# A change to a kernel

A Trainium2 kernel in raw Bass. Each change is traced through the code before it is run; then its result is given, and at the end why.

## The inputs

From the reference program:

~~~python
D_MODEL = 1024
BATCH = 1
SEQ = 1024
DEPTH = 1
DEC_BATCH = 8
DEC_SEQ = 4
PAST_LEN = 8192
PAGE_SIZE = 128
D_MIX = D_MODEL
D_CONV = D_MIX // 2
D_LRU = D_MIX - D_CONV
CONV_GROUPS = 8
LRU_HEADS = 8
LRU_HEAD_DIM = D_LRU // LRU_HEADS
CONV_WIDTH = 31
LRU_CONV_WIDTH = 4
LRU_C = 8.0
D_FF = 2816
D_PLE = 256
D_IN = 2 * D_CONV + 2 * D_LRU
EPS = 1e-6
FFN_RES_WEIGHT = 0.5
kernel_name = "hymba_conformer_rglru_macaron_step"
~~~

The reference program's inputs, by name, type and shape:

~~~text
x_prompt: float32 [1, 1024, 1024]
x_sample: float32 [8, 4, 1024]
cache_conv: float32 [1, 8, 30, 512]
state_lru_conv: float32 [1, 8, 3, 512]
state_lru_h: float32 [1, 8, 512]
p_prompt: float32 [1, 1, 1024, 256]
p_sample: float32 [1, 8, 4, 256]
ffn1_pre_g: float32 [1, 1024]
ffn1_post_g: float32 [1, 1024]
ffn1_w_gu: float32 [1, 1024, 5632]
ffn1_w_down: float32 [1, 2816, 1024]
mix_pre_g: float32 [1, 1024]
mix_post_g: float32 [1, 1024]
w_in: float32 [1, 1024, 2048]
conv_w: float32 [1, 31, 512]
conv_b: float32 [1, 512]
conv_norm_g: float32 [1, 512]
lru_conv_w: float32 [1, 4, 512]
lru_conv_b: float32 [1, 512]
lru_wa: float32 [1, 8, 64, 64]
lru_ba: float32 [1, 512]
lru_wx: float32 [1, 8, 64, 64]
lru_bx: float32 [1, 512]
lru_lambda: float32 [1, 512]
w_out: float32 [1, 1024, 1024]
ffn2_pre_g: float32 [1, 1024]
ffn2_post_g: float32 [1, 1024]
ffn2_w_gu: float32 [1, 1024, 5632]
ffn2_w_down: float32 [1, 2816, 1024]
ple_norm_g: float32 [1, 1024]
ple_w_gate: float32 [1, 1024, 1024]
ple_w_proj: float32 [1, 256, 1024]
ple_post_g: float32 [1, 1024]
~~~

## The kernel

This version passes the check below. Parts that the changes do not touch are left out, as marked.

~~~python
from contextlib import ExitStack
import concourse.bass as bass
from concourse import mybir
F32 = mybir.dt.float32
F32R = mybir.dt.float32r
ALU = mybir.AluOpType
ACT = mybir.ActivationFunctionType
P = 128
D = 1024
KT = D // P
FF = 2816
NJ = 4
PLE = 256
PT = PLE // P
SEQ, NB, DEC = 1024, 8, 4
TOK = SEQ + NB * DEC
NC = 3
C = TOK // NC
LAST = SEQ - 2 * C
CW, LW = 31, 4
CH, LH = CW - 1, LW - 1
BLK = 32
NBLK = 2 * NB + 1 + SEQ // BLK
NOUT = NBLK - 1
CG = 8
CSLOT = BLK // CG
EPS = 1e-6
G = 2
NI = FF // P // G
WIDE = 256
HALF = KT * WIDE // 2
PAIRS = KT // 2
SQ = 3
BANKS = 6
# ... lines 35 to 43 left out
OUT_UNITS = ((0, 1, 2, 3), (2, 3, 4, 5), (4, 5, 6, 7))
def out_tiles(c):
    return [2 * (n % 4) + t for n in OUT_UNITS[c] for t in range(2)]
PLE_SEQ = [(c, n) for c in range(NC) for n in OUT_UNITS[c]]
def ring_plan():
    at, n = {}, 0
    def put(*key):
        nonlocal n
        at[key if len(key) > 1 else key[0]] = n
        n += 1
    def put_ple(c, v, ts):
        for t in ts:
            put("ple", c, v % 4, t)
# ... lines 57 to 84 left out
    for c in range(NC):
        for m in out_tiles(c):
            put("wout", c, m)
    at["ffn", 1] = n
    n += NI * STEP
    for u in PLE_SEQ[:2]:
        put_ple(*u, (0, 1))
    for c in range(NC):
        for k in range(PT):
# ... lines 94 to 109 stand in the diff
         + [("conv", c, NJ) for c in range(NC)]
         + [(n, c, KT) for c in range(NC) for n in ("post2", "pre3")]
         + [(n, c, KT) for c in range(NC) for n in ("post3", "pre4")]
         + [("post4", c, KT) for c in range(NC)])
NORM = {(n, c): i for i, (n, c, _) in enumerate(NORMS)}
TILES = [t for _, _, t in NORMS]
BEHIND = [i for i, (n, _, _) in enumerate(NORMS) if not n.startswith("pre")]
SQ0 = [sum(TILES[:i]) for i in range(len(TILES) + 1)]
ADD0 = [sum(t - 1 for t in TILES[:i]) for i in range(len(TILES) + 1)]
CHAIN = list(range(len(NORMS)))
CHAIN[NORM["pre3", 0]], CHAIN[NORM["post2", 1]] = NORM["post2", 1], NORM["pre3", 0]
POS = {i: n for n, i in enumerate(CHAIN)}
PAIR_SLOTS = ((0, 1), (2, 3, 4), (5, 6, 7), (8, 9, 10), (11, 12, 13), (14, 15))
def aux_plan():
    at, n = {}, 0
# ... lines 125 to 132 stand in the diff
        for t in slots:
            at["conv", t] = n
            n += 1
# ... lines 136 to 139 left out
    for i in CHAIN[first:]:
        norm(i)
    return at
RING, RING_N = ring_plan()
AUX = aux_plan()
WIDE0 = {"ffn1": 0, "mix": 2 * NI, "ffn2": 2 * NI + 16, "ple": 4 * NI + 16}
N_WIDE = WIDE0["ple"] + 8
# ... lines 147 to 169 left out
def cols(c):
    return slice(C * c, C * c + C)
def build(nc, a, out):
    ctx = ExitStack()
    with ctx:
        base = (nc.sbuf_base + 63) // 64 * 64
        at = [base]
        def place(name, shape, dt=F32, offset=None):
            size = 4
            for s in shape[1:]:
                size *= s
            if offset is None:
                offset = at[0]
                at[0] += (size + 31) // 32 * 32
            t = nc.alloc_sbuf_tensor_at(name, [P] + list(shape[1:]), dt, offset=offset)
            return t, offset, offset + (size + 31) // 32 * 32
        def tile(name, shape, dt=F32):
            return place(name, shape, dt)[0]
        x_hi = tile("x_hi", [P, KT, TOK], F32R)
        x_lo = tile("x_lo", [P, KT, TOK], F32R)
        w_hi = [tile(f"w_hi{s}", [P, KT * WIDE], F32R) for s in range(2)]
        w_lo = [tile(f"w_lo{s}", [P, KT * WIDE], F32R) for s in range(2)]
        raw = tile("raw", [P, KT * WIDE])
        rstd_pre = tile("rstd_pre", [P, TOK])
        rstd_post, norm_at, _ = place("rstd_post", [P, 2, C])
# ... lines 195 to 201 stand in the diff
        eps_t = tile("eps_t", [P, 1])
        sp = tile("sp", [P, 8, NJ])
        st_out = tile("st_out", [P, NJ, 36])
        pool0 = at[0]
        acc = tile("acc", [P, KT, TOK])
        a_hi = tile("a_hi", [P, G, TOK], F32R)
        a_lo = tile("a_lo", [P, G, TOK], F32R)
        wd_hi, wd_at, _ = place("wd_hi", [P, G * D], F32R)
        wd_lo = tile("wd_lo", [P, G * D], F32R)
        tmp_g, tmp_at, _ = place("tmp_g", [P, 2, C])
# ... lines 212 to 214 left out
        rawd, rawd_at, _ = place("rawd", [P, G * D])
        ffn_end = at[0]
        x_in = place("x_in", [P, 3 * NC - 1, D], offset=pool0)[0]
        x_in8 = place("x_in8", [P, 1, D], offset=wd_at + 4096)[0]
# ... lines 219 to 225 stand in the diff
        row = 4 * TOK
        gt_size = 4 * NBLK * BLK
        gt_last, _, e = place("gt_last", [P, NBLK, BLK], offset=g_at)
        gsrc = [place(f"gsrc{b}", [P, SEQ + NB * BLK], offset=g_at + gt_size * b)[0] for b in range(2)]
        conv_mid = place("conv_mid", [P, TOK], offset=g_at + gt_size)[0]
        even_at = g_at + gt_size + 4 * (SEQ + NB * BLK)
        gt_even, _, mix_end = place("gt_even", [P, NBLK, BLK], offset=even_at)
        gt_odd, _, eo = place("gt_odd", [P, NBLK, BLK], offset=yl_at + 6 * row)
        assert eo <= g_at
        assert max(ffn_end, mix_end) <= nc.sbuf_usable_end, (ffn_end, mix_end, nc.sbuf_usable_end)
        zt, _, e = place("zt", [P, SEQ // BLK + NB, BLK], offset=norm_at)
        assert e <= sq_at
        zs = place("zs", [P, NB, BLK], offset=sq_at)[0]
        rev, _, e = place("rev", [P, NJ, 4 * BLK], offset=norm_at)
# ... lines 240 to 242 left out
        hs = place("hs", [P, NJ, TOK], offset=yl_at + 4 * row)[0]
        gate_raw = place("gate_raw", [P, 2, NJ, P], offset=yl_at + 2 * row)[0]
        ux_p, _, e = place("ux_p", [P, 2, LH + C], offset=yh_at)
        ux_s, _, e = place("ux_s", [P, 2, NB, LH + DEC], offset=e)
        lru_q = place("lru_q", [P, 2, C], offset=e)[0]
        xc_hi, _, e = place("xc_hi", [P, 2, C], F32R, offset=e)
        lru_a = place("lru_a", [P, 2, C], offset=e)[0]
        xc_lo, _, e = place("xc_lo", [P, 2, C], F32R, offset=e)
        gw_hi, _, e = place("gw_hi", [P, 2, NJ, P], F32R, offset=e)
        gw_lo, _, e = place("gw_lo", [P, 2, NJ, P], F32R, offset=e)
        xc, _, e = place("xc", [P, 2, C], offset=e)
        lru_r, _, e = place("lru_r", [P, 2, C], offset=e)
        lru_i, _, e = place("lru_i", [P, 2, C], offset=e)
        toep_first, _, e = place("toep_first", [P, CG, 2, P], offset=e)
        assert e <= yl_at
        glu = place("glu", [P, 2, C], offset=yl_at + 4 * row)[0]
        oc, _, e = place("oc", [P, KT, C], offset=g_at)
        st_stage, _, e = place("st_stage", [P, NJ * P], offset=e)
        ge, _, e = place("ge", [P, 2, C], offset=e)
        assert e <= mix_end
        toep_dram = nc.dram_tensor("toeplitz", (NJ * P, 2, BLK, BLK), F32, kind="Internal").ap()
        ps = ctx.enter_context(nc.psum_tensor("ps", [P, BANKS, 512], F32))
        ps_aux = ctx.enter_context(nc.psum_tensor("ps_aux", [P, 2, 512], F32))
        def f32(t):
            return t.bitcast(F32)
        def oc_tile(c, m, n=1):
            return oc[:, m:m + n, :] if c == 0 else acc[:, m:m + n, cols(c - 1)]
        def acc_tile(c, m, n=1):
# ... lines 271 to 276 stand in the diff
                return rstd_pre[:, cols(c)]
            return rstd_post[:, BEHIND.index(i) % 2, :]
        def vec(name, k):
            return params[:, ROW[name] + k:ROW[name] + k + 1]
# ... lines 281 to 288 left out
        def sem(name):
            return ctx.enter_context(nc.semaphore(name))
# ... lines 291 to 293 left out
        psum_full = sem("psum_full")
        psum_free = sem("psum_free")
# ... lines 296 to 299 left out
        wide_lo = sem("wide_lo")
# ... lines 301 to 310 left out
        root_done = sem("root_done")
        spread_out = sem("spread_out")
# ... lines 313 to 348 left out
        conv_out = [sem(f"conv_out{j}") for j in range(NJ)]
        states_out = sem("states_out")
        p_read = sem("p_read")
# ... lines 352 to 358 stand in the diff
        down_src = [a[f"ffn{f}_w_down"][0].rearrange("(i t p) n -> i p t n", t=G, p=P)
                    for f in (1, 2)]
        win_src = a["w_in"][0].rearrange("(k p) (u n) -> u p k n", p=P, n=WIDE)
# ... lines 362 to 399 left out
        def load_x(eng, c):
            for q in range(3):
                n, r0 = (P, C * c + P * q) if q < 2 else (C - 2 * P, C * c + 2 * P)
# ... lines 403 to 409 left out
        def load_rows(eng, half):
# ... lines 411 to 420 left out
            eng.dma_start(st_rows[NB * LH:NB * LH + NB, :], a["state_lru_h"][0]).then_inc(rows_in, 16)
# ... lines 422 to 426 left out
        def inverse(i):
            b = 4 * (POS[i] % 2)
            return std[:, b:b + 3]
        @block.sync
        def _(sp_eng):
            eng = sp_eng
            def load_wide(v, src=None):
                src = wide_src(v) if src is None else src
                for h in range(2):
                    if not isinstance(v, int) or v > 0:
                        eng.wait_ge(wide_lo, v * 2 + (h - 1))
# ... lines 438 to 444 left out
            def ffn_loads(f):
# ... lines 446 to 450 left out
                    load_down(i + d0, down_src[f][i])
                    load_wide(i * 2 + (v0 + 2), gu_src[f][0, i + 1])
                    load_wide(i * 2 + (v0 + 3), gu_src[f][1, i + 1])
# ... lines 454 to 469 stand in the diff
            load_x(eng, 2)
            load_wide(1)
            ffn_loads(0)
# ... lines 473 to 487 left out
            for g, name in enumerate(("lru_wa", "lru_wx")):
                w = a[name][0].rearrange("(j two) r n -> two r j n", two=2)
                for half in range(2):
                    eng.dma_start(gate_raw[64 * half:64 * half + 64, g, :, 64 * half:64 * half + 64],
                                  w[half]).then_inc(gate_in, 16)
# ... lines 493 to 502 left out
            for dst, r in ((out["lconv_p"][0, 0], 0),
                           (out["lconv_s"][0].rearrange("b w n -> (b w) n"), LH),
                           (out["h_p"][0], LH + NB * LH), (out["h_s"][0], LH + NB * LH + 1)):
                eng.dma_start(dst, st_stage[r:r + dst.shape[0], :]).then_inc(states_out, 16)
# ... lines 507 to 510 left out
            eng.wait_ge(x_lo_done, 3 * PAIRS + PAIRS)
# ... lines 512 to 514 left out
            for c in range(NC):
                for q in range(3):
                    n, r0 = (P, C * c + P * q) if q < 2 else (C - 2 * P, C * c + 2 * P)
                    if c == 2 and q == 2:
                        n = LAST - 2 * P
                        eng.dma_start(p_in[n:n + NB * DEC, 8, :],
                                      a["p_sample"][0].rearrange("b t n -> (b t) n")
                                      ).then_inc(p_read, 16)
                    eng.dma_start(p_in[0:n, 3 * c + q, :], a["p_prompt"][0, 0, r0:r0 + n, :]
# ... lines 524 to 533 stand in the diff
        @block.gpsimd
        def _(eng):
            eng.memset(ident[:, :], 0.0).then_inc(const_ready, 1)
            eng.memset(ones[:, 0:1], 1.0 / (P * KT)).then_inc(const_ready, 1)
            eng.memset(ones[:, 1:2], 1.0 / (P * NJ)).then_inc(const_ready, 1)
# ... lines 539 to 545 stand in the diff
                for q in range(4):
                    n0 = P * j + BLK * q
                    eng.dma_start(gt(j)[BLK * q + 2:BLK * q + BLK, 0:2 * NB:2, :],
                                  a["cache_conv"][0, :, :, n0:n0 + BLK].rearrange("b w n -> w b n")
                                  ).then_inc(cache_in[j % 2], 16)
            def store_states(j):
                eng.wait_ge(gt_done, 2 * j + 2)
                eng.wait_ge(cache_in[j % 2], 64 * (j // 2 + 1))
                for q in range(4):
                    r0, n0 = BLK * q, P * j + BLK * q
                    eng.dma_start(out["conv_p"][0, 0, :, n0:n0 + BLK],
                                  gt(j)[r0 + 2:r0 + BLK, NBLK - 1, :]).then_inc(conv_out[j], 16)
# ... lines 558 to 560 left out
                    eng.dma_start(out["conv_s"][0, :, CH - DEC:CH, n0:n0 + BLK].rearrange(
                        "b w n -> w b n"), gt(j)[r0:r0 + DEC, 1:2 * NB:2, :]).then_inc(conv_out[j], 16)
            def zero_blocks(j, n):
                eng.memset(gt(j)[:, 0:2 * NB, :], 0.0).then_inc(gt_zero, 1)
                eng.memset(gt(j)[:, 2 * NB, :], 0.0).then_inc(gt_zero, 1)
                eng.wait_ge(gt_zero, 2 * n + 2)
                load_cache(j)
            def inverse_root(name, c):
                i = NORM[name, c]
                if POS[i] > 1:
                    eng.wait_ge(aux_full, AUX["spread", CHAIN[POS[i] - 2]] + 1)
                eng.wait_ge(mean_done, POS[i] + 1)
                eng.tensor_tensor(inverse(i), std[:, 8:11], std[:, 12:15], ALU.pow
                                  ).then_inc(root_done, 1)
# ... lines 575 to 579 left out
            eng.wait_ge(psum_full, RING["ffn", 0] + NI * STEP)
# ... lines 581 to 585 left out
            eng.wait_ge(x_lo_done, 3 * PAIRS)
            eng.wait_ge(sq_done, SQ0[NORM["pre2", 2] + 1])
# ... lines 588 to 602 left out
        def _(eng):
            def bank(n, ncols=C):
                if n >= BANKS:
                    eng.wait_ge(psum_free, n - BANKS + 1)
                return ps[:, n % BANKS, 0:ncols]
            def bank_at(base_n, off):
                eng.wait_ge(psum_free, base_n + (off - BANKS + 1))
# ... lines 610 to 616 left out
            def tile_product(dst, s, t, c, mid=None, xs=(x_hi, x_lo)):
                for k in range(KT):
                    wh, wl = wide(s, k, t)
                    mm = passes(dst, wh, wl, xs[0][:, k, cols(c)], xs[1][:, k, cols(c)],
                                k == 0, k == KT - 1)
                    if k == KT - 1:
                        mm.then_inc(psum_full, 1)
                    if mid:
                        mid(k)
            def start_products(c, ts, mid=None):
                dsts = [bank(RING["first", c, t]) for t in ts]
                for k in range(KT):
                    if c == 0 and k % 4 == 0 and ts[0] != 3:
                        eng.wait_ge(wide_lo, ts[0] + k // 4 + 1)
                    eng.wait_ge(psum_free, RING["xT", c, k] + 1)
                    for dst, t in zip(dsts, ts):
                        wh, wl = wide(t // 2, k, t % 2)
                        mm = passes(dst, wh, wl, x_hi[:, k, cols(c)], x_lo[:, k, cols(c)],
                                    k == 0, k == KT - 1)
                        if k == KT - 1:
                            mm.then_inc(psum_full, 1)
                    if mid:
                        mid(k)
            def norm_sum(name, c):
                i = NORM[name, c]
                n = AUX["norm", i]
                eng.wait_ge(add_done, ADD0[i + 1])
                if i == FIRST:
# ... lines 645 to 650 stand in the diff
                    mm = eng.matmul(ps_aux[:, n % 2, q:q + 1], ssum[:, i % 2, t0:t0 + P],
                                    scale, start=True, stop=True)
                mm.then_inc(aux_full, 1)
            def norm_spread(name, c):
                i = NORM[name, c]
                n = AUX["spread", i]
                eng.wait_ge(root_done, POS[i] + 1)
                if i == FIRST:
                    eng.wait_ge(aux_free, LAST_GATED)
                elif i > 0:
                    eng.wait_ge(spread_out, POS[i])
                for q in range(3):
                    w = min(P, C - P * q)
                    mm = eng.matmul(ps_aux[:, n % 2, P * q:P * q + w],
                                    inverse(i)[:, q:q + 1].broadcast_to([P, P]), ident[:, P - w:P],
                                    start=True, stop=True)
                mm.then_inc(aux_full, 1)
            def down_products(f, i, c, ms=range(KT), mid=None):
                Q = NI * NC * G * f
                eng.wait_ge(a_lo_done, i * (NC * G) + (Q + 2 * c + 2))
                for m in ms:
                    off = down_tile(f, i, c, m)
                    bank_at(i * STEP, off)
                    dst = ps[:, off % BANKS, 0:C]
                    for t in range(G):
                        sl = slice(t * D + m * P, t * D + m * P + P)
                        mm = passes(dst, wd_hi[:, sl], wd_lo[:, sl], a_hi[:, t, cols(c)],
                                    a_lo[:, t, cols(c)], t == 0, t == G - 1)
                    mm.then_inc(psum_full, 1)
# ... lines 680 to 690 left out
            def wide_ready(f, i, s):
                eng.wait_ge(wide_lo, i * 4 + (2 * WIDE0[f"ffn{f + 1}"] + 2 * (s + 1)))
# ... lines 693 to 700 left out
            def ffn_first(f, x0, mid):
                for c in range(NC):
                    eng.wait_ge(x_lo_done, x0 + PAIRS * (c + 1))
# ... lines 704 to 734 left out
            def to_features(src, n, c, k):
                dst = bank(n)
                for q in range(3):
                    w = min(P, C - P * q)
                    mm = eng.transpose(dst[:, P * q:P * q + w],
                                       src(3 * c + q)[0:w, k * P:k * P + P], ident[0:w, 0:w])
                mm.then_inc(psum_full, 1)
# ... lines 742 to 749 left out
            dst = bank(RING["params"], 512)
# ... lines 751 to 753 left out
            for j in range(NJ):
                mm = eng.transpose(dst[:, 2 * P + 32 * j:2 * P + 32 * j + 32],
                                   st_rows[0:32, j * P:j * P + P], ident[0:32, 0:32])
            mm.then_inc(psum_full, 1)
# ... lines 758 to 780 left out
            def vg_group(c, ns, mid=None):
                dsts = [bank(RING["vg", c, n]) for n in ns]
                for k in range(KT):
                    if k % 2 == 0:
                        eng.wait_ge(x_lo_done, PAIRS * c + k // 2 + 1)
                    for dst, n in zip(dsts, ns):
                        wh, wl = wide(n // 2, k, n % 2)
                        mm = passes(dst, wh, wl, x_hi[:, k, cols(c)], x_lo[:, k, cols(c)],
                                    k == 0, k == KT - 1)
                        if k == KT - 1:
                            mm.then_inc(psum_full, 1)
# ... lines 792 to 803 left out
            eng.wait_ge(wide_lo, 2 * (WIDE0["mix"] + 1))
            eng.wait_ge(x_lo_done, PAIRS)
            for n in range(4):
                if n == 2:
                    eng.wait_ge(wide_lo, 2 * (WIDE0["mix"] + 2))
# ... lines 809 to 820 left out
            def in_unit(u, behind=None, mid=None):
                eng.wait_ge(wide_lo, 2 * (WIDE0["mix"] + u + 1))
# ... lines 823 to 828 left out
            def conv_slot(t):
# ... lines 830 to 833 left out
                elif t == 1:
                    eng.wait_ge(spread_out, FIRST)
# ... lines 836 to 841 left out
                for cc in range(CG):
                    dst = ps_aux[:, n % 2, cc * NOUT:cc * NOUT + NOUT]
                    for back in range(2):
                        mm = eng.matmul(dst, toep(t)[:, cc, back, :],
                                        gt(j)[:, 1 - back:1 - back + NOUT, CG * s + cc],
                                        start=back == 0, stop=back == 1)
                mm.then_inc(aux_full, 1)
            in_unit(2, mid=lambda c, t, k: (c, t, k) == (0, 0, 1) and norm_spread("pre2", 2))
            in_unit(3)
            for p, slots in enumerate(PAIR_SLOTS):
                u, c = 4 + p // NC, p % NC
                if c == 0:
                    eng.wait_ge(wide_lo, 2 * (WIDE0["mix"] + u + 1))
# ... lines 855 to 871 left out
            eng.wait_ge(psum_free, n - BANKS + 1)
            for j in range(NJ):
                mm = eng.transpose(ps[0:36, n % BANKS, j * P:j * P + P], st_out[:, j, :], ident[:, :])
            mm.then_inc(psum_full, 1)
            in_unit(7, lambda n: gelu_hook(n + 6))
            def out_unit(c, n):
                v = WIDE0["mix"] + 8 + n
                eng.wait_ge(wide_lo, 2 * (v + 1))
# ... lines 880 to 904 left out
            def first_norms(c, t, k):
# ... lines 906 to 913 left out
                if (c, t, k) == (2, 0, 4):
                    norm_sum("pre3", 2)
                if (c, t, k) == (2, 1, 3):
                    norm_spread("pre3", 2)
            ffn_first(1, 3 * PAIRS, first_norms)
            with eng.Fori(1, NI - 1) as i:
                ffn_step(1, i)
            ffn_last(1, "post3", "pre4")
            def p_to_features():
                eng.wait_ge(p_read, 16 * 10)
# ... lines 924 to 935 stand in the diff
                q = n % 4
                for t in range(2):
                    dst = bank(RING["ple", c, q, 2 + t])
                    for k in range(PT):
                        sl = slice(k * D + (2 * q + t) * P, k * D + (2 * q + t) * P + P)
                        mm = passes(dst, wd_hi[:, sl], wd_lo[:, sl], a_hi[:, k, cols(c)],
                                    a_lo[:, k, cols(c)], k == 0, k == PT - 1)
                    mm.then_inc(psum_full, 1)
            def ple_unit(s, mid=None):
# ... lines 945 to 962 stand in the diff
            eng.wait_ge(down_lo, 2 * NI + 1)
            eng.wait_ge(psum_free, RING["pT", 2, 1] + 1)
            ple_proj(*PLE_SEQ[0])
            ple_proj(*PLE_SEQ[1])
            ple_unit(2)
            ple_unit(3)
            def fifth(t, k):
                if (t, k) == (0, 3):
                    norm_sum("pre4", 1)
                if (t, k) == (1, 1):
                    norm_spread("pre4", 1)
                if (t, k) == (1, 7):
                    norm_sum("post3", 2)
            def ninth(t, k):
                if (t, k) == (0, 3):
                    norm_sum("pre4", 2)
                if (t, k) == (1, 1):
                    norm_spread("pre4", 2)
                if (t, k) == (1, 6):
                    norm_sum("post4", 0)
            ple_unit(4, fifth)
# ... lines 984 to 997 stand in the diff
            own = [0]
            def done(ins):
                own[0] += 1
                ins.then_inc(act_own, 1)
                eng.wait_ge(act_own, own[0])
            def split_half(v, h, s=None, gain=None, last_use=None):
# ... lines 1004 to 1007 left out
                if last_use is not None and h == 0:
                    eng.wait_ge(psum_full, last_use)
                eng.wait_ge(raw_in[h], v * 16 + 16)
                if gain is None:
                    sl = slice(h * HALF, (h + 1) * HALF)
                    eng.activation(w_hi[s][:, sl], raw[:, sl], ACT.Copy).then_inc(wide_hi, 1)
# ... lines 1014 to 1021 left out
            def split_down(d, last_use=None):
                if last_use is not None:
                    eng.wait_ge(psum_full, last_use)
                eng.wait_ge(rawd_in, d * 16 + 16)
                eng.activation(wd_hi[:, :], rawd[:, :], ACT.Copy).then_inc(down_hi, 1)
            def square(i, m, src, src_sem=None, count=None, offset=0.0):
                if src_sem is not None:
                    eng.wait_ge(src_sem, count)
                if m == 0:
                    if i > 1:
                        eng.wait_ge(aux_full, AUX["norm", i - 2] + 1)
                    dst = ssum[:, i % 2, :]
                else:
# ... lines 1035 to 1037 left out
                    dst = sq[:, n % SQ, :]
                eng.activation(dst, src, ACT.Square, bias=offset).then_inc(sq_done, 1)
            def mean(name, c):
# ... lines 1041 to 1043 left out
                if i > 0:
                    eng.wait_ge(root_done, POS[i])
                eng.activation(std[:, 8:11], ps_aux[:, n % 2, 0:3], ACT.Identity, bias=eps_t[:, :]
                               ).then_inc(mean_done, 1)
            def spread(name, c):
                i = NORM[name, c]
                n = AUX["spread", i]
                eng.wait_ge(aux_full, n + 1)
                eng.activation(rstd_tile(i), ps_aux[:, n % 2, 0:C], ACT.Copy).then_inc(spread_out, 1)
# ... lines 1053 to 1056 left out
            def apply_pair(name, c, x0, src, q):
                i = NORM[name, c]
                eng.wait_ge(x_new, x0 + PAIRS * c + q + 1)
# ... lines 1060 to 1070 left out
            def hidden_hi(f, i, c, h):
                R, Q = RING["ffn", f], NI * NC * G * f
                eng.wait_ge(prod_done, NC * G * i + (Q + 2 * c + h + 1))
                if not isinstance(i, int) or i:
                    eng.wait_ge(psum_full, STEP * i + (R - STEP + 4 * NC + KT * (c + 1)))
                eng.activation(a_hi[:, h, cols(c)], tmp_a[:, h, :], ACT.Copy).then_inc(a_hi_done, 1)
# ... lines 1077 to 1116 left out
            def ffn_last(f, post, pre, x0):
                i = NI - 1
                half = halves(f, i)
# ... lines 1120 to 1158 left out
            def feature(c, ks):
                for k in ks:
                    n = RING["xT", c, k]
                    eng.wait_ge(psum_full, n + 1)
# ... lines 1163 to 1200 left out
            def p_to_features():
                for c in range(NC):
                    for k in range(PT):
                        n = RING["pT", c, k]
                        eng.wait_ge(psum_full, n + 1)
# ... lines 1206 to 1235 left out
            eng.activation(gw_hi[:, :, :, :], gate_raw[:, :, :, :], ACT.Copy).then_inc(gw_hi_done, 1)
            split_wide(WIDE0["mix"] + 3)
            def conv_evict(t):
# ... lines 1239 to 1246 left out
                eng.activation(zt[:, SEQ // BLK:, CG * s:CG * s + CG], src[:, 0:2 * NB:2, :],
                               ACT.Copy).then_inc(aux_free, 1)
# ... lines 1249 to 1253 left out
            def lru_high(p):
# ... lines 1255 to 1257 left out
                eng.activation(xc_hi[:, :, :], xc[:, :, :], ACT.Copy).then_inc(xc_hi_done, 1)
            def lru_gates(p):
                if p:
                    eng.wait_ge(scan_done, 2 * p)
                for x in (2 * p, 2 * p + 1):
                    j, t = lru_tile(x)[0], x % 2
                    for which, dst, bias in (("r", lru_r, "lru_ba"), ("i", lru_i, "lru_bx")):
                        n = AUX[which, x]
                        eng.wait_ge(aux_full, n + 1)
                        eng.activation(dst[:, t, :], ps_aux[:, n % 2, 0:C], ACT.Sigmoid,
                                       bias=vec(bias, j)).then_inc(aux_free, 1)
# ... lines 1269 to 1310 left out
            def conv_silu(c):
                for j in range(NJ):
                    eng.wait_ge(cn_done, NJ * c + j + 1)
                    done(eng.activation(conv_row(j)[:, cols(c)], conv_row(j)[:, cols(c)], ACT.Silu,
                                        scale=vec("conv_norm_g", j)))
# ... lines 1316 to 1338 left out
            def oc_copy(c, m):
                n = RING["wout", c, m]
                eng.wait_ge(psum_full, n + 1)
# ... lines 1342 to 1403 left out
            def first_down(c, m):
                n = down_tile(1, 0, c, m)
                if m == 0:
                    eng.wait_ge(x_lo_done, 3 * PAIRS + PAIRS * (c + 2))
                    eng.wait_ge(psum_free, n)
                eng.wait_ge(psum_full, n + 1)
# ... lines 1410 to 1438 left out
            def gates(s, ts=(0, 1)):
                c, n = PLE_SEQ[s]
                for t in ts:
                    eng.wait_ge(psum_free, RING["ple", c, n % 4, t] + 1)
                    z = acc[:, 2 * (n % 4) + t, cols(c)]
                    eng.activation(z, z, ACT.Sigmoid).then_inc(gate_sig, 1)
            def gate_unit(s):
                gates(s)
                next_split(s)
            def next_split(s):
                c, n = PLE_SEQ[s]
                if c == 2 and n < 6 or c < 2 and n not in OUT_UNITS[c + 1]:
                    split_wide(WIDE0["ple"] + n + 2)
            def z_squares(c, ms=range(KT)):
                i = NORM["post4", c]
                for b in ms:
# ... lines 1455 to 1472 stand in the diff
            gates(0)
            pre4_pair(1, 1)
            next_split(0)
            gates(1)
            p_to_features()
            next_split(1)
            pre4_pair(1, 2)
            gate_unit(2)
            pre4_pair(1, 3)
            gate_unit(3)
# ... lines 1483 to 1485 left out
            spread("pre4", 1)
            gates(4)
            mean("post3", 2)
# ... lines 1489 to 1494 stand in the diff
            z_squares(0)
            mean("pre4", 2)
            spread("pre4", 2)
            gates(8)
            mean("post4", 0)
# ... lines 1500 to 1518 stand in the diff
            def mark(ins):
                own[0] += 1
                ins.then_inc(dve_own, 1)
# ... lines 1522 to 1525 left out
            def bank(n):
                eng.wait_ge(psum_full, n + 1)
                return ps[:, n % BANKS, 0:C]
            def bank_at(reg, n):
                eng.wait_ge(psum_full, reg + (n + 1))
                return ps[:, n % BANKS, 0:C]
            def split_tile(v, k, s=None, gain=None):
# ... lines 1533 to 1535 left out
                if k % 4 == 0:
                    eng.wait_ge(wide_hi, v * 2 + (h + 1))
                    if gain is None:
                        sl = slice(h * HALF, (h + 1) * HALF)
                        eng.tensor_tensor(w_lo[s][:, sl], raw[:, sl], f32(w_hi[s][:, sl]),
                                          ALU.subtract).then_inc(wide_lo, 1)
# ... lines 1542 to 1546 left out
                if k % 4 == 3:
                    ins.then_inc(wide_lo, 1)
# ... lines 1549 to 1558 left out
            def add_square(i, m):
# ... lines 1560 to 1562 left out
                eng.tensor_tensor(ssum[:, i % 2, :], ssum[:, i % 2, :], sq[:, (ADD0[i] + m - 1) % SQ, :],
                                  ALU.add
                                  ).then_inc(add_done, 1)
            def add_squares(name, c):
                i = NORM[name, c]
                for m in range(1, TILES[i]):
                    add_square(i, m)
            def rstd(name, c):
# ... lines 1571 to 1576 stand in the diff
                                           ALU.mult))
                eng.wait_ge(dve_own, n)
                for h in range(2):
                    t = src(c, m + h)[:, 0, :]
                    n = mark(eng.scalar_tensor_tensor(t, t, gain(m + h),
                                                      f32(x_hi[:, m + h, cols(c)]),
                                                      ALU.mult, ALU.add))
                if mid:
                    mid()
                eng.wait_ge(dve_own, n)
                eng.tensor_tensor(two, two, f32(x_lo[:, m:m + 2, cols(c)]), ALU.add
                                  ).then_inc(x_new if pre else y_fin, 1)
                for p in ((q - 1, q) if q == 3 else (q - 1,)):
                    if pre and p >= 0:
                        eng.wait_ge(x_hi_done, x0 + PAIRS * c + p + 1)
# ... lines 1592 to 1597 left out
            def scaled(f, i, c, h, up):
# ... lines 1599 to 1603 left out
                eng.tensor_tensor((tmp_u if up else tmp_g)[:, h, :], src, rstd_pre[:, cols(c)],
                                  ALU.mult).then_inc(psum_free, 1)
# ... lines 1606 to 1653 left out
            def down(f, i, c, m):
                off = down_tile(f, i, c, m)
                src = bank_at(i * STEP, off)
                if isinstance(i, int) and i == 0:
                    eng.tensor_copy(acc[:, m, cols(c)], src).then_inc(psum_free, 1)
# ... lines 1659 to 1751 left out
            def vectors():
                eng.wait_ge(psum_full, RING["params"] + 1)
# ... lines 1754 to 1790 left out
            def low(c, k):
                n = RING["xT", c, k]
                eng.wait_ge(sq_done, SQ0[NORM["pre1", c]] + k + 1)
# ... lines 1794 to 1854 left out
            def glu_mult(k, c, j):
                eng.wait_ge(sig_done, k + 1)
                w = parts(c)
                dst = gsrc[j % 2][:, C * c:C * c + w]
                ins = eng.tensor_tensor(dst, dst, glu[:, k % 2, 0:w], ALU.mult)
                if c == 2:
                    dst = new_tokens(j)
# ... lines 1862 to 1876 left out
            eng.wait_ge(psum_full, RING["vg", 0, 0] + 1)
# ... lines 1878 to 1898 left out
            eng.wait_ge(psum_full, RING["ffn", 0] + NI * STEP)
# ... lines 1900 to 1913 left out
            def to_channels(j):
# ... lines 1915 to 1918 left out
                eng.tensor_copy(conv_row(j)[:, SEQ:TOK].rearrange("p (b t) -> p b t", b=NB),
                                zs[:, :, 0:DEC]).then_inc(conv_back, 1)
# ... lines 1921 to 1993 left out
            def lru_one_minus(p):
                eng.wait_ge(lru_act, 5 * p + 5)
                eng.scalar_tensor_tensor(lru_q[:, :, :], lru_q[:, :, :], 1.0, lru_r[:, :, :], ALU.add,
                                         ALU.mult).then_inc(lru_gain, 1)
# ... lines 1998 to 2080 left out
            for n in range(12):
# ... lines 2082 to 2084 left out
                if n == 6:
                    split_wide(WIDE0["mix"] + 8)
                    k = RING["state"]
                    eng.wait_ge(psum_full, k + 1)
                    eng.tensor_copy(st_stage[0:36, :], ps[0:36, k % BANKS, :]).then_inc(psum_free, 1)
# ... lines 2090 to 2152 left out
            with eng.Fori(1, NI - 1) as i:
                ffn_step(1, i)
            ffn_last(1, "post3", "pre4", 6 * PAIRS)
# ... lines 2156 to 2168 stand in the diff
            def next_split(s):
                c, n = PLE_SEQ[s]
                if c == 2 and n < 6 or c < 2 and n not in OUT_UNITS[c + 1]:
                    split_wide(WIDE0["ple"] + n + 2)
            def ple_unit(s):
                gates(s)
                gated(s)
# ... lines 2176 to 2181 stand in the diff
            gates(0)
            post3_pair(1, 1)
            next_split(0)
            gates(1)
            p_to_features()
            gated(0)
            gated(1)
            next_split(1)
# ... lines 2190 to 2195 left out
            gates(4)
            gated(4)
            next_split(4)
            for q in range(4):
                post3_pair(2, q)
                if q < 3:
                    ple_unit(5 + q)
            add_squares("post4", 0)
# ... lines 2204 to 2232 stand in the diff
    return 2 * u + t, c, t
_INS = ["x_prompt", "x_sample", "cache_conv", "state_lru_conv", "state_lru_h", "p_prompt",
        "p_sample", "ffn1_pre_g", "ffn1_post_g", "ffn1_w_gu", "ffn1_w_down", "mix_pre_g",
# ... lines 2236 to 2238 left out
        "ple_post_g"]
_OUTS = [("y_prompt", (1, SEQ, D)), ("y_sample", (NB, DEC, D)), ("conv_p", (1, 1, CH, NJ * P)),
# ... lines 2241 to 2259 left out
~~~

## The check

Each version is built for the chip and then run in the instruction-level simulator with its race detector on. The run must end, and the outputs must be finite and agree with the reference within bounds. A version can fail by a data race, a semaphore race, a deadlock, NaN or inf, wrong values, a read of memory that it has not written, or a refusal by the build. The simulator fills memory that was never written with NaN and refuses most reads of bytes that still belong to an earlier tile.

## Change 1, to the kernel above

~~~diff
--- before.py
+++ after.py
@@ -94,16 +94,21 @@
             put("pT", c, k)
     for u in PLE_SEQ[:2]:
         put_ple(*u, (2, 3))
-    for c, v in PLE_SEQ[2:]:
-        for t in range(4):
-            put_ple(c, v, (t,))
-            if (c, v, t) == (2, 7, 0):
-                for s in range(6):
-                    put("yT", 0, s)
-    for s in range(6):
-        put("yT", 1, s)
-    for s in range(6):
-        put("yT", 2, s)
+    for c, v in PLE_SEQ[2:11]:
+        put_ple(c, v, range(4))
+        if (c, v) == PLE_SEQ[7]:
+            for h in range(6):
+                put("x", 1, h)
+    for h in range(6):
+        put("y", 0, h)
+    for h in range(6):
+        put("y", 1, h)
+    for t, hs in ((0, range(3)), (1, range(3, 6)), (2, ()), (3, ())):
+        put_ple(*PLE_SEQ[11], (t,))
+        for h in hs:
+            put("x", 2, h)
+    for h in range(6):
+        put("y", 2, h)
     return at, n
 NORMS = ([("pre1", c, KT) for c in range(NC)]
          + [(n, c, KT) for c in range(NC) for n in ("post1", "pre2")]
@@ -125,8 +130,11 @@
     first = NORM["conv", 0]
     def norm(i):
         nonlocal n
-        at["norm", i], at["spread", i] = n, n + 1
-        n += 2
+        at["norm", i] = n
+        n += 1
+        if i < NORM["post4", 1]:
+            at["spread", i] = n
+            n += 1
     for i in CHAIN[:first]:
         norm(i)
     for p, slots in enumerate(PAIR_SLOTS):
@@ -195,7 +203,8 @@
         ssum = tile("ssum", [P, 2, C])
         std = tile("std", [P, 16])
         sq, sq_at, _ = place("sq", [P, SQ, C])
-        ident = tile("ident", [P, P])
+        ident_r = tile("ident", [P, P], F32R)
+        ident = ident_r[:, :].bitcast(F32)
         ones = tile("ones", [P, P])
         params = tile("params", [P, 3 * P])
         half_g = tile("half_g", [P, 2 * KT])
@@ -219,7 +228,8 @@
         rows = place("rows", [P, 3 * P], offset=wd_at)[0]
         st_rows = place("st_rows", [P, NJ * P], offset=wd_at + 4 * 3 * P)[0]
         p_in = place("p_in", [P, 3 * NC, PLE], offset=tmp_at)[0]
-        y_stage = place("y_stage", [P, 2, D], offset=rawd_at)[0]
+        y_stage, _, e = place("y_stage", [P, 9, D // 2], offset=tmp_at)
+        assert e <= ffn_end
         at[0] = pool0
         y_hi, yh_at, _ = place("y_hi", [P, KT, TOK], F32R)
         y_lo, yl_at, g_at = place("y_lo", [P, KT, TOK], F32R)
@@ -271,6 +281,14 @@
             return acc[:, m:m + n, cols(c)]
         def piece(i):
             return x_in[:, i, :] if i < 3 * NC - 1 else x_in8[:, 0, :]
+        def tokens(c, h):
+            return C * c + min(P * (h % 3), C - P)
+        def y_piece(c, h):
+            if c == 1:
+                return y_stage[:, h, :]
+            if h < 3:
+                return y_stage[:, 6 + h, :]
+            return raw[:, 512 * (h - 3):512 * (h - 3) + 512]
         def rstd_tile(i):
             name, c, _ = NORMS[i]
             if name.startswith("pre"):
@@ -352,7 +370,8 @@
         pt_hi = sem("pt_hi")
         gate_sig = sem("gate_sig")
         y_fin = sem("y_fin")
-        y_out = [sem(f"y_out{s}") for s in range(2)]
+        y_gain = sem("y_gain")
+        y_out = [sem(f"y_out{c}") for c in range(NC)]
         block = ctx.enter_context(nc.Block())
         gu_src = [a[f"ffn{f}_w_gu"][0].rearrange("(k p) (s i n) -> s i p k n", p=P, s=2, n=WIDE)
                   for f in (1, 2)]
@@ -454,16 +473,17 @@
                 load_down(d0 + NI - 1, down_src[f][NI - 1])
                 load_wide(v0 + 2 * NI)
                 load_wide(v0 + 2 * NI + 1)
-            def store(n):
-                c, q = divmod(n, 3)
-                w, r0 = min(P, C - P * q), C * c + P * q
-                eng.wait_ge(psum_free, RING["yT", c, 2 * q + 1] + 1)
-                if n == 8:
-                    w = LAST - 2 * P
-                    eng.dma_start(out["y_sample"].rearrange("b t n -> (b t) n"),
-                                  y_stage[w:w + NB * DEC, n % 2, :]).then_inc(y_out[n % 2], 16)
-                eng.dma_start(out["y_prompt"][0, r0:r0 + w, :], y_stage[0:w, n % 2, :]
-                              ).then_inc(y_out[n % 2], 16)
+            def store(c, h):
+                q, half = h % 3, h // 3
+                lo, r0, to = C * c + P * q - tokens(c, h), C * c + P * q, slice(512 * half, 512 * half + 512)
+                n = P - lo
+                eng.wait_ge(psum_free, RING["y", c, h] + 1)
+                if c == 2 and q == 2:
+                    n = LAST - 2 * P
+                    eng.dma_start(out["y_sample"].rearrange("b t n -> (b t) n")[:, to],
+                                  y_piece(c, h)[lo + n:P, :]).then_inc(y_out[c], 16)
+                eng.dma_start(out["y_prompt"][0, r0:r0 + n, to], y_piece(c, h)[lo:lo + n, :]
+                              ).then_inc(y_out[c], 16)
             load_rows(eng, 1)
             load_wide(0)
             load_x(eng, 1)
@@ -524,10 +544,11 @@
                                   ).then_inc(p_read, 16)
             for v in range(WIDE0["ple"] + 2, N_WIDE):
                 load_wide(v)
-            for n in range(9):
-                store(n)
-            for s in range(2):
-                eng.wait_ge(y_out[s], (96, 64)[s])
+            for c in range(NC):
+                for h in range(6):
+                    store(c, h)
+            for c in range(NC):
+                eng.wait_ge(y_out[c], (96, 96, 128)[c])
             for j in range(NJ):
                 eng.wait_ge(conv_out[j], 16 * 12)
             eng.wait_ge(states_out, 64)
@@ -539,7 +560,7 @@
             eng.memset(eps_t[:, :], EPS).then_inc(const_ready, 1)
             eng.memset(std[:, 12:15], -0.5).then_inc(const_ready, 1)
             eng.wait_ge(const_ready, 5)
-            eng.affine_select(out=ident[:, :], in_=ident[:, :], compare_op=ALU.not_equal, fill=1.0,
+            eng.affine_select(out=ident_r[:, :], in_=ident[:, :], compare_op=ALU.not_equal, fill=1.0,
                               base=0, pattern=[[-1, P]], channel_multiplier=1
                               ).then_inc(const_ready, 1)
             def load_cache(j):
@@ -645,6 +666,8 @@
                     eng.wait_ge(aux_free, LAST_GATED - 1)
                 elif i > 0:
                     eng.wait_ge(mean_done, POS[i])
+                if i == NORM["post4", 2]:
+                    eng.wait_ge(spread_out, POS[NORM["post4", 0]] + 1)
                 scale = ones[:, 0:1] if TILES[i] == KT else ones[:, 1:2]
                 for q in range(3):
                     t0 = min(P * q, C - P)
@@ -924,12 +947,12 @@
                 for c in range(NC):
                     for k in range(PT):
                         to_features(lambda i: p_in[:, i, :], RING["pT", c, k], c, k)
-            def ple_gates(c, n, mid=None):
+            def ple_gates(c, n, mid=None, ts=(0, 1)):
                 v = WIDE0["ple"] + n
                 eng.wait_ge(wide_lo, 2 * (v + 1))
                 if n == OUT_UNITS[c][0]:
                     eng.wait_ge(x_lo_done, 6 * PAIRS + PAIRS * (c + 1))
-                for t in range(2):
+                for t in ts:
                     tile_product(bank(RING["ple", c, n % 4, t]), v % 2, t, c,
                                  mid and (lambda k: mid(t, k)))
             def ple_proj(c, n):
@@ -945,18 +968,26 @@
                 ple_gates(*PLE_SEQ[s], mid)
                 ple_proj(*PLE_SEQ[s])
             def to_tokens(c):
-                for q in range(3):
-                    w = min(P, C - P * q)
-                    for half in range(2):
-                        n = RING["yT", c, 2 * q + half]
-                        eng.wait_ge(psum_free, n - BANKS + 1)
-                        for k in range(4):
-                            kk = 4 * half + k
-                            eng.wait_ge(y_fin, PAIRS * c + kk // 2 + 1)
-                            mm = eng.transpose(ps[0:w, n % BANKS, k * P:k * P + P],
-                                               acc[:, kk, C * c + P * q:C * c + P * q + w],
-                                               ident[:, :])
-                        mm.then_inc(psum_full, 1)
+                for h in range(6):
+                    t0, dst = tokens(c, h), bank(RING["y", c, h], 512)
+                    for k in range(4):
+                        kk = 4 * (h // 3) + k
+                        if c == 0:
+                            eng.wait_ge(y_fin, kk // 2 + 1)
+                        else:
+                            eng.wait_ge(y_gain, KT * (c - 1) + out_tiles(c).index(kk) + 1)
+                        mm = eng.transpose(dst[:, k * P:k * P + P], acc[:, kk, t0:t0 + P], ident[:, :])
+                    mm.then_inc(psum_full, 1)
+            def x_to_tokens(c, hs):
+                for h in hs:
+                    t0, dst = tokens(c, h), bank(RING["x", c, h], 512)
+                    for k in range(4):
+                        kk, to = 4 * (h // 3) + k, slice(k * P, k * P + P)
+                        eng.matmul(dst[:, to], x_hi[:, kk, t0:t0 + P], ident_r[:, :], start=True,
+                                   stop=False)
+                        mm = eng.matmul(dst[:, to], x_lo[:, kk, t0:t0 + P], ident_r[:, :],
+                                        start=False, stop=True)
+                    mm.then_inc(psum_full, 1)
             ple_gates(*PLE_SEQ[0])
             ple_gates(*PLE_SEQ[1])
             p_to_features()
@@ -984,14 +1015,17 @@
             ple_unit(5, lambda t, k: (t, k) == (0, 2) and norm_spread("post3", 2))
             ple_unit(6)
             ple_unit(7)
+            x_to_tokens(1, range(6))
             ple_unit(8, ninth)
             ple_unit(9, lambda t, k: (t, k) == (0, 3) and norm_spread("post4", 0))
-            tenth = {(0, 2): norm_sum, (1, 2): norm_spread}
-            ple_unit(10, lambda t, k: (t, k) in tenth and tenth[t, k]("post4", 1))
-            ple_unit(11, lambda t, k: (t, k) == (0, 7) and to_tokens(0))
+            ple_unit(10, lambda t, k: (t, k) == (1, 2) and norm_sum("post4", 1))
+            to_tokens(0)
+            to_tokens(1)
+            for t in range(2):
+                ple_gates(*PLE_SEQ[11], ts=(t,))
+                x_to_tokens(2, range(3 * t, 3 * t + 3))
+            ple_proj(*PLE_SEQ[11])
             norm_sum("post4", 2)
-            norm_spread("post4", 2)
-            to_tokens(1)
             to_tokens(2)
         @block.scalar
         def _(eng):
@@ -1455,18 +1489,21 @@
                     m = out_tiles(c)[b]
                     square(i, b, acc[:, m, cols(c)], psum_free,
                            RING["ple", c, m // 2, 2 + m % 2] + 1)
-            def stage_out(c):
-                for q in range(3):
-                    w, n = min(P, C - P * q), 3 * c + q
-                    if n >= 2:
-                        eng.wait_ge(y_out[n % 2], 16 * (n // 2))
-                    for half in range(2):
-                        k = RING["yT", c, 2 * q + half]
-                        eng.wait_ge(psum_full, k + 1)
-                        if q + half == 0:
-                            eng.wait_ge(psum_free, k)
-                        eng.activation(y_stage[0:w, n % 2, 512 * half:512 * half + 512],
-                                       ps[0:w, k % BANKS, :], ACT.Copy).then_inc(psum_free, 1)
+            def to_rows(what, c, hs):
+                for h in hs:
+                    n = RING[what, c, h]
+                    if h == 3 and c == 0:
+                        eng.wait_ge(wide_lo, 2 * N_WIDE)
+                    if h == 0 and c == 2:
+                        eng.wait_ge(y_out[0], 96)
+                    eng.wait_ge(psum_full, n + 1)
+                    eng.wait_ge(psum_free, n)
+                    eng.activation(y_piece(c, h), ps[:, n % BANKS, :], ACT.Copy).then_inc(psum_free, 1)
+            def gained(c, ms=range(KT)):
+                for b in ms:
+                    m = out_tiles(c)[b]
+                    z = acc[:, m, cols(c)]
+                    eng.activation(z, z, ACT.Copy, scale=vec("ple_post_g", m)).then_inc(y_gain, 1)
             def pre4_pair(c, q):
                 apply_pair("pre4", c, 6 * PAIRS, acc_tile, q)
             split_down(2 * NI, RING["ffn", 1] + NI * STEP)
@@ -1489,6 +1526,8 @@
             next_split(4)
             spread("post3", 2)
             for q in range(4):
+                if q == 3:
+                    to_rows("x", 1, range(6))
                 pre4_pair(2, q)
                 if q < 3:
                     gate_unit(5 + q)
@@ -1500,19 +1539,21 @@
             next_split(8)
             spread("post4", 0)
             z_squares(1)
-            gate_unit(9)
+            gates(9)
+            next_split(9)
+            gained(1)
             mean("post4", 1)
-            spread("post4", 1)
-            gate_unit(10)
+            gates(10)
             z_squares(2, range(6))
+            to_rows("y", 0, range(6))
+            gained(2, range(6))
             gates(11, (0,))
-            stage_out(0)
+            to_rows("x", 2, range(3))
             gates(11, (1,))
+            to_rows("x", 2, range(3, 6))
             z_squares(2, (6, 7))
             mean("post4", 2)
-            spread("post4", 2)
-            stage_out(1)
-            stage_out(2)
+            gained(2, (6, 7))
         @block.vector
         def _(eng):
             own = [0]
@@ -1571,6 +1612,9 @@
                 i = NORM[name, c]
                 eng.wait_ge(spread_out, POS[i] + 1)
                 return rstd_tile(i)
+            def bank_last(n):
+                eng.wait_ge(psum_free, n)
+                return bank(n)
             def apply_pair(post, c, x0, src, gain, pre, q, mid=None):
                 r, m, two = rstd(post, c), 2 * q, src(c, 2 * q, 2)
                 n = mark(eng.tensor_tensor(two, two, r.unsqueeze(1).broadcast_to([P, 2, C]),
@@ -2156,13 +2200,13 @@
             def gates(s, ts=(0, 1)):
                 c, n = PLE_SEQ[s]
                 for t in ts:
-                    src = bank(RING["ple", c, n % 4, t])
+                    src = bank_last(RING["ple", c, n % 4, t])
                     eng.tensor_tensor(acc[:, 2 * (n % 4) + t, cols(c)], src, rstd("pre4", c), ALU.mult
                                       ).then_inc(psum_free, 1)
             def gated(s):
                 c, n = PLE_SEQ[s]
                 for t in range(2):
-                    src = bank(RING["ple", c, n % 4, 2 + t])
+                    src = bank_last(RING["ple", c, n % 4, 2 + t])
                     eng.wait_ge(gate_sig, 2 * s + t + 1)
                     z = acc[:, 2 * (n % 4) + t, cols(c)]
                     eng.tensor_tensor(z, src, z, ALU.mult).then_inc(psum_free, 1)
@@ -2176,6 +2220,16 @@
                 next_split(s)
             def finish(c, q):
                 apply_pair("post4", c, None, acc_tile, lambda m: vec("ple_post_g", m), None, q)
+            def finish_rows(c):
+                i = NORM["post4", c]
+                eng.wait_ge(root_done, POS[i] + 1)
+                for h in range(6):
+                    n, y = RING["y", c, h], y_piece(c, h)
+                    eng.wait_ge(psum_full, n + 1)
+                    eng.wait_ge(psum_free, n)
+                    r = inverse(i)[:, h % 3:h % 3 + 1]
+                    eng.scalar_tensor_tensor(y, ps[:, n % BANKS, :], r, y, ALU.mult, ALU.add
+                                             ).then_inc(psum_free, 1)
             def post3_pair(c, q):
                 apply_pair("post3", c, 6 * PAIRS, acc_tile, half_gain(1), "pre4", q)
             split_down(2 * NI)
@@ -2204,29 +2258,23 @@
             gates(8)
             gated(8)
             next_split(8)
+            finish(0, 0)
             add_squares("post4", 1)
-            finish(0, 0)
-            finish(0, 1)
             gates(9)
             gated(9)
             next_split(9)
-            finish(0, 2)
-            finish(0, 3)
-            ple_unit(10)
-            finish(1, 0)
-            gates(11, (0,))
+            for q in range(1, 4):
+                finish(0, q)
+            gates(10)
+            gated(10)
             for m in range(1, 6):
                 add_square(NORM["post4", 2], m)
-            finish(1, 1)
-            eng.wait_ge(psum_free, RING["ple", 2, 3, 1])
-            gates(11, (1,))
+            finish_rows(1)
+            gates(11)
             gated(11)
             add_square(NORM["post4", 2], 6)
             add_square(NORM["post4", 2], 7)
-            finish(1, 2)
-            finish(1, 3)
-            for q in range(4):
-                finish(2, q)
+            finish_rows(2)
 def lru_tile(x):
     u, r = divmod(x, 6)
     c, t = divmod(r, 2)
~~~

### Trace

1. Hunks in order.
 - Ring plan: units s=2..10 take four entries each; x(1,0..5) follows s=7, y0 and y1 follow s=10, s=11 is interleaved with x(2,·), and y2 is last.
 - `aux_plan`: no "spread" entry for post4 1 and 2.
 - `ident_r` is F32R; `ident` is its F32 view.
 - `y_stage` becomes [P,9,512] at `tmp_at`.
 - Helpers `tokens` and `y_piece`; the latter uses `raw`.
 - Semaphores `y_gain` and three `y_out`.
 - Sync: `store(c, h)` and the final waits.
 - Pool: `affine_select` writes `ident_r`.
 - PE: extra wait in `norm_sum`, `ts` in `ple_gates`, new `to_tokens` and `x_to_tokens`, new tail order.
 - ScalarE: `to_rows`, `gained`, new tail order.
 - VectorE: `bank_last`, `finish_rows`, new tail order.

2. Ring order against PE order. PE issues units 2..7, x1 (6), units 8, 9, 10, y0, y1, then gate t0 of 11, x2 0..2, gate t1, x2 3..5, proj 11 (t2, t3), y2. The plan lists the same. `(c, v) == PLE_SEQ[7]` is (1,5), the end of chunk 1. `put_ple` keys on v % 4, and so do the readers. Agreed.

3. Does `psum_free`, incremented by two engines, stay ordered? `gates` and `gated` now use `bank_last`, with `wait_ge(psum_free, n)`. `to_rows` and `finish_rows` also wait for n before freeing entry n. Entry n is therefore released only after all lower ones, and PE's `n - BANKS + 1` speaks of exactly entry n-6. No bank is rewritten under a reader.

4. Can that strict order deadlock around x1? ScalarE runs gate_unit(7) at q=2, then `to_rows("x", 1, ...)` at q=3 before pre4_pair(2,3). The wait needs gated(7), which VectorE runs in ple_unit(7), before post3_pair(2,3). VectorE's gates(8) then needs x1 freed, and post3_pair(2,3) needs x_hi_done from pre4_pair(2,3), which follows `to_rows` on ScalarE. Nothing in `to_rows` depends on post3_pair(2,3). No cycle.

5. Middle of the tail. VectorE: gates/gated/next_split 8, finish(0,0), add_squares post4 1. finish(0,0) needs spread post4 0, which comes from PE unit 9 at (0,3). Unit 9 t0 needs entry n-6 = x1,4 free and wide unit 5, split at s=5; both hold. ScalarE reaches `spread("post4", 0)` after next_split(8), then z_squares(1), matching add_squares. PE's norm_sum post4 1 at unit 10 (1,2) needs those adds and the mean of post4 0. Progress holds.

6. End of the tail. ScalarE: gates(10), six squares of chunk 2, to_rows y0, gained(2, 0..5), gates(11,t0), x2 0..2, gates(11,t1), x2 3..5. VectorE: gated(10), add_square 1..5, finish_rows(1), gates(11), gated(11). The squares use a ring of three, drained by add_square before finish_rows(1). finish_rows(1) needs y0 freed by ScalarE and root_done for post4 1, whose mean precedes gates(10). VectorE's gates t1 needs x2 0..2 freed, and ScalarE reaches those after t0. gated t2 needs x2 3..5, which ScalarE reaches after t1. The chain runs forward.

7. `y_gain`. Does PE's index match? out_tiles(1) = 4,5,6,7,0,1,2,3 and out_tiles(2) = 0..7; gained increments in that order, 8 for chunk 1, then 6 and 2. The wait `KT * (c - 1) + index + 1` names the right increment. The in-place gain follows z_squares of the same tiles on ScalarE; z_squares waited for VectorE's write.

8. y_stage placement: 9·2048 = 18432 bytes from tmp_at. Lines 212 to 214 are left out, so the total cannot be formed from print. `tmp_g` is 2816 bytes and rawd 8192; p_in takes 9216 from tmp_at. Three further temporaries of 2816 would give 19456, but those lines are hidden. Do old users conflict? p_in was last read by the pT transposes, and rawd by the splits that `down_lo` covers; PE passed both before x1, and ScalarE waits for psum_full of x1. Slots 6..8 come later still. Ordered.

9. `raw` as y rows. Columns 0..1535 of 2048. At h == 3, c == 0 the wait is wide_lo ≥ 2·N_WIDE. Splits happen at s=0,1,4,5,8,9 for units 2..7, so all eight finish with next_split(9), which VectorE runs before finish(0,1). Reached, and no later load of raw exists.

10. Reuse of slots 6..8 and raw by chunk 2: x2 waits y_out[0] ≥ 96, six DMAs of 16, the full count the Trainium skill's DMA page asks for. Sync gets there since its ple weight loads wait only on wide_lo. Chunk 2 has eight DMAs (two sample halves): 128. Final waits agree.

11. Geometry. Chunk 2, q=2: tokens = 704+224 = 928, lo = 32, n = 320-256 = 64; prompt rows 960..1023 come from partitions 32..95, sample rows from 96..127. Other chunks: n = 96. norm_sum's column q uses the same `min(P*q, C-P)` start, so `inverse(i)[:, h % 3]` is per token correctly. The result is y·gain·rstd + x, as finish computes.

12. AUX banks. Call post4 0's norm n and its spread n+1; post4 1 is n+2, post4 2 is n+3. n+2 reuses n's bank, covered by mean_done; n+3 reuses the spread's bank, covered by the added `spread_out` wait. inverse_root for post4 2 looks up the spread of post4 0, which exists. Its buffer is the other parity from post4 1, which finish_rows(1) reads. Closed.

13. Operands. x_to_tokens pairs F32R with F32R; each 128-column group is started and finished before the next start clears the bits, so bit clearing harms nothing (the Trainium skill's PSUM page). ident_r is written as F32R by affine_select after the F32 memset and a wait. finish_rows has one PSUM input, an SBUF scalar and an SBUF tensor. Activation Copy takes a [P,1] scale, which the Trainium skill allows as a pointer operand.

14. Weighing: no fault was found. The riskiest new access is ScalarE writing `raw` and y_stage over older tiles; `eng.wait_ge(wide_lo, 2 * N_WIDE)` and `eng.wait_ge(y_out[0], 96)` close it, with PE's order covering p_in and rawd. Remaining doubt lies in hidden lines and the `assert e <= ffn_end`. The forecast is a pass.

Verdict before the run: it passes the check (chance of passing: 82 in 100).

### Result

The version passed the check. It also gave the right result on a Trainium2 chip.

## Why change 1 passed

A near version read memory that it had not written, or went out of bounds:

~~~text
RuntimeError: Attempt to read data for sbuf tensor ident_r_62 (id: 19) accessed memory that's potentially conflicting with
  - ident_61 (line 192, 
~~~

From that version to this one:

~~~diff
--- before.py
+++ after.py
@@ -204,6 +204,6 @@
         std = tile("std", [P, 16])
         sq, sq_at, _ = place("sq", [P, SQ, C])
-        ident, ident_at, _ = place("ident", [P, P])
-        ident_r = place("ident_r", [P, P], F32R, offset=ident_at)[0]
+        ident_r = tile("ident", [P, P], F32R)
+        ident = ident_r[:, :].bitcast(F32)
         ones = tile("ones", [P, P])
         params = tile("params", [P, 3 * P])
@@ -561,5 +561,5 @@
             eng.memset(std[:, 12:15], -0.5).then_inc(const_ready, 1)
             eng.wait_ge(const_ready, 5)
-            eng.affine_select(out=ident[:, :], in_=ident[:, :], compare_op=ALU.not_equal, fill=1.0,
+            eng.affine_select(out=ident_r[:, :], in_=ident[:, :], compare_op=ALU.not_equal, fill=1.0,
                               base=0, pattern=[[-1, P]], channel_multiplier=1
                               ).then_inc(const_ready, 1)
~~~

The easiest place to break is the identity matrix, which is now used under two dtypes. `x_to_tokens` multiplies `x_hi` and `x_lo`, both F32R, by `ident_r[:, :]`, while the transposes keep using the F32 `ident`.

What keeps it right is `ident = ident_r[:, :].bitcast(F32)`: there is one tensor, and `ident` is a view of it. The memset through the view, the `affine_select` with `out=ident_r[:, :]`, and every PE read therefore touch the same tensor.

The near version placed a second tensor, `ident_r`, at `offset=ident_at` and wrote only `ident`. Its message says that a read of `ident_r_62` "accessed memory that's potentially conflicting with" `ident_61`: the bytes belonged to the other tensor. The reader is likely the matmul in `x_to_tokens`; the printed part of the message does not name the instruction.

The rule comes from the check's own text and the message: most reads of bytes that still belong to another tile are refused, even when the values there are the intended ones.

The other risks close in code too: `bank_last` orders `psum_free` across two engines, and `eng.wait_ge(y_out[0], 96)` guards reuse of the staging slots.

The trace in hindsight. The forecast was right. Step 13 decided the point the near version failed on: it has `ident_r` "written as F32R by affine_select after the F32 memset and a wait", and step 1 had called `ident` its F32 view. It did not say that a second tensor at the same offset would be refused, and step 14 ranked `raw` and `y_stage` as the riskiest access instead.

Recounted and correct: 18432, 9216 and 19456 bytes; waits of 96 and 128; n = 64 with lo = 32; x1,4 as the entry six before unit 9's first.

Step 8 rested on left-out lines for the space total; the result settles that `assert e <= ffn_end` holds. The root order on Pool is also not printed.

To carry over. When a change reads the same SBUF bytes under a second dtype, without writing them through the second name first, check that the second name is a bitcast view of the tensor that was written, not a separate tensor placed at its offset.
